# A change to a kernel

A Trainium2 kernel in Tile. Each change is traced through the code before it is run; then its result is given, and at the end why.

## The inputs

From the reference program:

~~~python
D_MODEL = 1024
BATCH = 1
SEQ = 256
DEPTH = 2
D_MIX = D_MODEL
GLA_HEADS = 4
GLA_DK = 64
GLA_DV = 128
GLA_QK = GLA_HEADS * GLA_DK
GLA_WIDTH = GLA_HEADS * GLA_DV
GLA_LOWRANK = 16
GLA_TAU = 16.0
GLA_CHUNK = 64
SSD_HEADS = 8
SSD_HEADDIM = 64
SSD_WIDTH = SSD_HEADS * SSD_HEADDIM
SSD_GROUPS = 2
SSD_STATE = 64
SSD_BC = SSD_GROUPS * SSD_STATE
SSD_CONV = 4
SSD_CONV_DIM = SSD_WIDTH + 2 * SSD_BC
SSD_CHUNK = 128
D_FF = 3584
N_EXPERTS = 8
TOP_K = 2
EPS = 1e-6
IN_SIZES = (GLA_QK, GLA_QK, GLA_WIDTH, GLA_WIDTH, GLA_LOWRANK,
            SSD_WIDTH, SSD_WIDTH, SSD_BC, SSD_BC, SSD_HEADS)
IN_SPLITS = [int(s) for s in np.cumsum(IN_SIZES)[:-1]]
D_IN_PROJ = int(sum(IN_SIZES))
kernel_name = "hybrid_gla_ssd_adaln_moe_trunk"
~~~

The reference program's inputs, by name, type and shape:

~~~text
x: float32 [1, 256, 1024]
c: float32 [1, 1024]
ada_w: float32 [2, 1024, 6144]
ada_b: float32 [2, 6144]
norm1_w: float32 [2, 1024]
w_in: float32 [2, 1024, 2840]
gla_a_w: float32 [2, 16, 256]
gla_a_b: float32 [2, 256]
gla_norm_w: float32 [2, 128]
conv_w: float32 [2, 4, 768]
conv_b: float32 [2, 768]
dt_bias: float32 [2, 8]
a_log: float32 [2, 8]
d_skip: float32 [2, 8]
ssd_norm_w: float32 [2, 512]
w_out: float32 [2, 1024, 1024]
norm2_w: float32 [2, 1024]
ffn_w_gate: float32 [1, 1024, 3584]
ffn_w_up: float32 [1, 1024, 3584]
ffn_w_down: float32 [1, 3584, 1024]
router_w: float32 [1, 1024, 8]
moe_w_gate: float32 [1, 8, 1024, 3584]
moe_w_up: float32 [1, 8, 1024, 3584]
moe_w_down: float32 [1, 8, 3584, 1024]
final_norm_w: float32 [1024]
~~~

## The kernel

This version passes the check below. Parts that the changes do not touch are left out, as marked.

~~~python
from collections import deque
from contextlib import ExitStack
import concourse.bass as bass
import concourse.tile as tile
from concourse import mybir
from concourse._compat import with_exitstack
F = mybir.dt.float32
R = mybir.dt.float32r
BF = mybir.dt.bfloat16
I32 = mybir.dt.int32
U32 = mybir.dt.uint32
AF = mybir.ActivationFunctionType
OP = mybir.AluOpType
AX = mybir.AxisListType
P = 128
D = 1024
DK = D // P
NL = 2
FF = 3584
FC = 512
NFC = FF // FC
NE = 8
EPS = 1e-6
RAW = 6
NH = 4
def dram(ap, offset, dims):
    return bass.AP(tensor=ap.tensor, offset=ap.offset + offset, ap=dims)
@with_exitstack
def trunk(ctx: ExitStack, tc: tile.TileContext, a: dict, out: bass.AP):
    nc = tc.nc
    pe, dve, act, pool, sp = nc.tensor, nc.vector, nc.scalar, nc.gpsimd, nc.sync
    const = ctx.enter_context(tc.tile_pool(name="const", bufs=1))
    wpool = ctx.enter_context(tc.tile_pool(name="wpool", bufs=NH))
    main = ctx.enter_context(tc.tile_pool(name="main", bufs=1))
    psum = ctx.enter_context(tc.tile_pool(name="psum", bufs=1, space=bass.MemoryType.PSUM))
    ctx.enter_context(tc.manual_schedule())
    uid = [0]
    def nm(s):
        uid[0] += 1
        return f"{s}_{uid[0]}"
    def ps_mm():
        return psum.tile([P, 512], F, name=nm("mm"), tag="mm", bufs=3)
    def ps_t():
        return psum.tile([P, 512], F, name=nm("pt"), tag="t", bufs=1)
    turn = [0]
    def ps_y(tag):
        return psum.tile([P, 512], F, name=nm("y"), tag=f"y{tag}", bufs=2)
    def ps_pair():
        turn[0] ^= 1
        return [ps_y(turn[0]), ps_y(turn[0])]
    def halves_of(t):
        return slice(t * P, (t + 1) * P)
    plan = []
    state = {"dma": 0, "next": 0, "part": None, "out": 0, "hold": False}
    extra, taken = [], {}
    raws, ready, later, sums = {}, deque(), deque(), deque()
    def w_item(view, shape):
        plan.append(("w", view, shape))
    def ada_item(l, j, i):
        plan.append(("ada", (l, j, i), [2, D]))
    def big(tag, shape, dt=F):
        return main.tile([P] + shape, dt, name=nm(tag), tag=tag)
    def lend(*tags):
        extra.extend(tags)
        pump()
    def pump():
        n = sum(1 for i in raws if i >= state["next"])
        while n < RAW + len(extra) and state["dma"] < len(plan):
            i = state["dma"]
            kind, what, shape = plan[i]
            state["dma"] += 1
            if kind == "bar":
                continue
            if kind == "ada":
                l, j, k = what
                view = a["ada_w"][l, k * 256:(k + 1) * 256, j * D:(j + 1) * D].rearrange("(k p) n -> p k n", p=P)
            elif kind == "adah":
                l, j, hf, k = what
                c0 = j * D + hf * 512
                view = a["ada_w"][l, k * 512:(k + 1) * 512, c0:c0 + 512].rearrange("(k p) n -> p k n", p=P)
            else:
                view = what
            if sum(1 for k in raws if taken.get(k) is None) < RAW:
                taken[i] = None
                r = wpool.tile([P] + shape, F, name=nm("raw"), tag="raw", bufs=RAW)
            else:
                taken[i] = next(g for g in extra if g not in [taken[k] for k in raws])
                r = big(taken[i], shape)
            if i == 1:
                load_x()
            if i > 8 and late:
                late.popleft()()
            sp.dma_start(r, view)
            raws[i] = r
            n += 1
    def split_half(r, shape, i):
        n = shape[0] // 2
        src = r[:, i * n:(i + 1) * n]
        h = wpool.tile([P, n] + shape[1:], R, name=nm("wh"), tag="wh", bufs=NH)
        act.activation(h, src, AF.Copy)
        lo = wpool.tile([P, n] + shape[1:], R, name=nm("wl"), tag="wl", bufs=NH)
        dve.tensor_tensor(lo, src, h.bitcast(F), op=OP.subtract)
        return i * n, n, h, lo
    def fill(limit=99):
        while limit and state["out"] < NH and state["next"] < len(plan):
            i = state["next"]
            kind, what, shape = plan[i]
            if kind == "bar":
                return
            r = raws[i]
            if kind == "w":
                if state["part"] is None:
                    ready.append(split_half(r, shape, 0))
                    state["part"] = 1
                    state["out"] += 1
                    limit -= 1
                    continue
                ready.append(split_half(r, shape, 1))
                state["part"] = None
                state["out"] += 1
                limit -= 1
            elif kind == "ada":
                ada_sum(*what, r)
            else:
                ada_half_sum(*what, r)
            state["next"] += 1
            del raws[i]
            pump()
    def pass_bar(limit=99):
        assert plan[state["next"]][0] == "bar"
        state["next"] += 1
        pump()
        fill(limit)
    def w_next():
        return ready.popleft()
    def w_done(n=1):
        state["out"] -= n
        if later:
            later.popleft()()
        if not state["hold"]:
            fill()
    first = main.tile([P, 512], F, name="first", tag="rt", bufs=2)
    prow, brow, c_rows, jp = first[:102, 0:P], first[:96, P:256], first[:DK, 256:384], first[:, 384:512].bitcast(I32)
    sp.dma_start(c_rows, a["c"].rearrange("b (k p) -> (b k) p", p=P))
    x = main.tile([P, 2, D], F, name="x")
    pool.iota(jp, pattern=[[1, P]], base=0, channel_multiplier=-1)
    ident = const.tile([P, P], F, name="ident")
    dve.tensor_scalar(ident, jp, 0.0, None, op0=OP.is_equal)
    mhalf = const.tile([P, 8], F, name="mhalf")
    pool.memset(mhalf, -0.5)
    ones = const.tile([P, 1], F, name="ones")
    pool.memset(ones, 1.0)
    dtb = const.tile([P, 3, NL, 8], F, name="dtb")
    gaw = const.tile([25, NL, 256], F, name="gaw")
    pool.memset(gaw, 0.0)
    rw = const.tile([P, DK, NE], F, name="rw")
    sw = const.tile([P, NL, DK, 24], F, name="sw")
    def load_x():
        for t in range(2):
            sp.dma_start(x[:, t, :], a["x"][0, t * P:(t + 1) * P, :])
    def small_loads():
        act.dma_start(brow, a["ada_b"].rearrange("l (s p) -> (l s) p", p=P))
        r0 = 0
        for name, n in (("norm1_w", 16), ("norm2_w", 16), ("gla_norm_w", 2), ("ssd_norm_w", 8), ("conv_b", 12)):
            act.dma_start(prow[r0:r0 + n, :], a[name].rearrange("l (k p) -> (l k) p", p=P))
            r0 += n
        act.dma_start(prow[r0:r0 + 48, :], a["conv_w"].rearrange("l w (k p) -> (l w k) p", p=P))
    small_loads()
    late = deque()
    def load_late(dst, src):
        late.append(lambda: sp.dma_start(dst, src))
    def load_sw(l):
        load_late(sw[:, l, :, 0:16], a["w_in"][l, :, 1536:1552].rearrange("(k p) n -> p k n", p=P))
        load_late(sw[:, l, :, 16:24], a["w_in"][l, :, 2832:2840].rearrange("(k p) n -> p k n", p=P))
    load_sw(0)
    for i, name in enumerate(("dt_bias", "a_log", "d_skip")):
        load_late(dtb[:, i], dram(a[name], 0, [[0, P], [8, NL], [1, 8]]))
    load_late(gaw[0:16], a["gla_a_w"].rearrange("l r d -> r l d"))
    load_late(gaw[24:25], a["gla_a_b"].rearrange("l (o d) -> o l d", o=1))
    load_sw(1)
    load_late(rw, a["router_w"][0].rearrange("(k p) e -> p k e", p=P))
    s_col = const.tile([P, DK], F, name="s_col")
    negA = const.tile([P, NL, 8], F, name="negA")
    pcol = const.tile([P, 102], F, name="pcol")
    bcol = const.tile([P, 2, 6, DK], F, name="bcol")
    mods = const.tile([P, NL, 6, DK], F, name="mods")
    msum = const.tile([P, NL, 6, DK], F, name="msum")
    pt = ps_t()
    pe.transpose(pt[:, :DK], c_rows, ident[:DK, :DK])
    act.activation(s_col, pt[:, :DK], AF.Silu)
    tri = const.tile([P, P], F, name="tri")
    dve.tensor_scalar(tri, jp, 0.0, None, op0=OP.is_ge)
    btri = const.tile([P, P], F, name="btri")
    dve.tensor_scalar(btri, jp, 0.0, 1.0 / 16.0, op0=OP.is_ge, op1=OP.mult)
    dve.memset(btri[0:64, 64:128], 0.0)
    bmask = btri.bitcast(I32)
    def pc(base, l, per, k):
        i = base + l * per + k
        return pcol[:, i:i + 1]
    def make_cols():
        p = ps_mm()
        pe.transpose(p[:, :102], prow, ident[:102, :102])
        pe.transpose(p[:, 128:224], brow, ident[:96, :96])
        act.activation(pcol, p[:, :102], AF.Copy)
        act.activation(bcol.rearrange("p l j k -> p (l j k)"), p[:, 128:224], AF.Copy)
    wide = {}
    accs = big("ada", [2, 2, 512])
    n_acc = [0]
    def ada_acc():
        n_acc[0] ^= 1
        return accs[:, n_acc[0]]
    def mult_add(acc, w, k):
        if k == 0:
            dve.tensor_scalar(acc, w, s_col[:, k:k + 1], None, op0=OP.mult)
        else:
            dve.scalar_tensor_tensor(acc, w, s_col[:, k:k + 1], acc, op0=OP.mult, op1=OP.add)
    def ada_cols(l, j, hf):
        ks = slice(4 * hf, 4 * hf + 4)
        p = ps_t()
        for k in range(4):
            pe.transpose(p[:, k * P:(k + 1) * P], wide[l, j][:, hf, k * P:(k + 1) * P], ident)
        junk = main.tile([P, 512], F, name=nm("rt"), tag="rt", bufs=2)
        for k in range(4):
            act.activation(junk[:, k * P:(k + 1) * P], p[:, k * P:(k + 1) * P], AF.Copy,
                           accum_out=msum[:, l, j, 4 * hf + k:4 * hf + k + 1])
        dve.tensor_tensor(mods[:, l, j, ks], msum[:, l, j, ks], bcol[:, l, j, ks], op=OP.add)
    def ada_half_sum(l, j, hf, i, r):
        if (l, j) not in wide:
            wide[l, j] = ada_acc()
        for kk in range(4):
            mult_add(wide[l, j][:, hf], r[:, kk], 4 * i + kk)
    def ada_half_cols(l, hf):
        ks = slice(4 * hf, 4 * hf + 4)
        p = ps_t()
        for j in (1, 0):
            for k in range(4):
                pe.matmul(p[:, 4 * j + k:4 * j + k + 1], wide[l, j][:, hf, k * P:(k + 1) * P], ones,
                          start=True, stop=True)
        dve.tensor_tensor(mods[:, l, 0:2, ks], p[:, 0:8].rearrange("p (j k) -> p j k", j=2), bcol[:, l, 0:2, ks],
                          op=OP.add)
    def ada_sum(l, j, i, r):
        if i == 0:
            ada_need(l, j - 2)
            wide[l, j] = ada_acc()
        acc = wide[l, j].rearrange("p h n -> p (h n)")
        for kk in range(2):
            mult_add(acc, r[:, kk], 2 * i + kk)
        if i == 3:
            sums.append(6 * l + j)
            later.extend([lambda: None] * 4)
            later.append(lambda: ada_cols(l, j, 0))
            later.append(lambda: (ada_cols(l, j, 1), sums.popleft()))
    def ada_need(l, j):
        while sums and sums[0] <= 6 * l + j:
            later.popleft()()
    def mm3(ps, xh, xl, wh, wl, start, stop):
        pe.matmul(ps, xh, wh, start=start, stop=False)
        pe.matmul(ps, xl, wh, start=False, stop=False)
        pe.matmul(ps, xh, wl, start=False, stop=stop)
    def row_bcast(col):
        row = main.tile([P, D], F, name=nm("row"), tag="row", bufs=1)
        for hf in range(2):
            p = ps_mm()
            for k in range(4):
                kk = hf * 4 + k
                pe.matmul(p[:, k * P:(k + 1) * P], col[:, kk:kk + 1].to_broadcast([P, P]), ident,
                          start=True, stop=True)
            act.activation(row[:, hf * 512:(hf + 1) * 512], p, AF.Copy)
        return row
    def rstd(ss, n, width):
        r = main.tile([P, n], F, name=nm("rs"), tag="rs", bufs=4)
        dve.tensor_scalar(r, ss, 1.0 / width, EPS, op0=OP.mult, op1=OP.add)
        pool.tensor_tensor(r, r, mhalf[:, 0:n], op=OP.pow)
        return r
    def row_stats(t):
        work = main.tile([P, 640], F, name=nm("xn"), tag="xn", bufs=2)
        ss = main.tile([P, 2], F, name=nm("ss"), tag="ss", bufs=2)
        def sq(hf):
            act.activation(work[:, P:], x[:, t, hf * 512:(hf + 1) * 512], AF.Square, accum_out=ss[:, hf:hf + 1])
        def finish():
            r = main.tile([P, 1], F, name=nm("rs"), tag="rs", bufs=4)
            dve.tensor_scalar(r, ss[:, 0:1], 1.0 / D, EPS, op0=OP.mult, op1=OP.add)
            dve.scalar_tensor_tensor(r, ss[:, 1:2], 1.0 / D, r, op0=OP.mult, op1=OP.add)
            pool.tensor_tensor(r, r, mhalf[:, 0:1], op=OP.pow)
            return r
        def diag(r):
            dve.tensor_scalar(work[:, :P], ident, r, None, op0=OP.mult)
            return work[:, :P]
        return sq, finish, diag
    def residual(y, row, t, hf):
        hs = slice(hf * 512, (hf + 1) * 512)
        tmp = main.tile([P, 512], F, name=nm("rt"), tag="rt", bufs=2)
        dve.tensor_tensor(tmp, y[hf], row[:, hs], op=OP.mult)
        dve.tensor_tensor(x[:, t, hs], x[:, t, hs], tmp, op=OP.add)
    def scaled(eng, tmp, src, scale, shift):
        for k in range(len(scale)):
            if eng is act and shift is None:
                act.activation(tmp[:, k], src[:, k], AF.Copy, scale=scale[k])
            elif eng is act:
                act.activation(tmp[:, k], src[:, k], AF.Identity, scale=scale[k], bias=shift[k])
            elif shift is None:
                dve.tensor_scalar(tmp[:, k], src[:, k], scale[k], None, op0=OP.mult)
            else:
                dve.tensor_scalar(tmp[:, k], src[:, k], scale[k], shift[k], op0=OP.mult, op1=OP.add)
    def split_tmp(src, scale):
        return main.tile([P, len(scale), src.shape[-1]], F, name=nm("sct"), tag="rt", bufs=2)
    def split_cols(dst_h, dst_l, src, scale, shift=None):
        tmp = split_tmp(src, scale)
        scaled(act, tmp, src, scale, shift)
        dve.tensor_copy(dst_h, tmp)
        dve.tensor_tensor(dst_l, tmp, dst_h.bitcast(F), op=OP.subtract)
    def split_pair(a0, a1, mid=None):
        tmps = [split_tmp(s_[2], s_[3]) for s_ in (a0, a1)]
        scaled(act, tmps[0], *a0[2:])
        scaled(dve, tmps[1], *a1[2:])
        if mid:
            mid()
        for i in (1, 0):
            act.activation((a0, a1)[i][0], tmps[i], AF.Copy)
        for i in (1, 0):
            dh, dl = (a0, a1)[i][:2]
            dve.tensor_tensor(dl, tmps[i], dh.bitcast(F), op=OP.subtract)
    def new_hT():
        h = main.tile([P, DK, 256], R, name=nm("hTh"), tag="hTh")
        lo = main.tile([P, DK, 256], R, name=nm("hTl"), tag="hTl")
        return h, lo
    def norm_cols(l, base, jsc, hf):
        am = main.tile([P, 4], F, name=nm("amh"), tag="amh", bufs=2)
        b0 = base + l * 8 + 4 * hf
        dve.scalar_tensor_tensor(am, mods[:, l, jsc, 4 * hf:4 * hf + 4], 1.0, pcol[:, b0:b0 + 4],
                                 op0=OP.add, op1=OP.mult)
        return am
    def transpose4(src, hf, p):
        for k in range(4):
            kk = 4 * hf + k
            pe.transpose(p[:, k * P:(k + 1) * P], src[:, kk * P:(kk + 1) * P], ident)
        return p.rearrange("p (k t) -> p k t", k=4)
    def norm_T(t, hf, dg, p):
        for k in range(4):
            kk = 4 * hf + k
            pe.matmul(p[:, k * P:(k + 1) * P], x[:, t, kk * P:(kk + 1) * P], dg, start=True, stop=True)
        return p.rearrange("p (k t) -> p k t", k=4)
    def norm_split(pvs, hT, t, ams, sh):
        ts_ = halves_of(t)
        split_pair(*[(hT[0][:, 4 * hf:4 * hf + 4, ts_], hT[1][:, 4 * hf:4 * hf + 4, ts_], pvs[hf],
                      [ams[hf][:, k:k + 1] for k in range(4)],
                      [sh[:, 4 * hf + k:4 * hf + k + 1] for k in range(4)]) for hf in range(2)])
    def down_part(ys, t, xT, part, first, last, hfs=(0, 1)):
        k, wh, wl = part
        for hf in hfs:
            hs = slice(hf * 512, (hf + 1) * 512)
            mm3(ys[t][hf], xT[0][:, k, halves_of(t)], xT[1][:, k, halves_of(t)], wh[:, 0, hs], wl[:, 0, hs],
                first, last)
    def last_parts(k0s):
        parts = []
        for k0 in k0s:
            for _ in range(2):
                k, n, wh, wl = w_next()
                parts.append((k0 + k, wh, wl))
        return parts
    def handoff(ys, row, xT, k0s, norm, t0_work):
        l, base, jsc, jsh = norm
        parts = last_parts(k0s)
        state["hold"] = True
        sq0, fin0, diag0 = row_stats(0)
        sq1, fin1, diag1 = row_stats(1)
        for hf in range(2):
# ... lines 368 to 376 left out
        for i, part in enumerate(parts):
            down_part(ys, 1, xT, part, False, i == 3, (1,))
            w_done()
            if i == 0:
                fill(1)
            if i == 1:
                pv = [norm_T(0, 0, dg0, ps_t()), norm_T(0, 1, dg0, ps_mm())]
            if i == 0:
                while later:
# ... lines 386 to 390 left out
        residual(ys[1], row, 1, 1)
        fill(1)
        sq1(1)
        r1 = fin1()
        fill(1)
        dg1 = diag1(r1)
        fill(1)
        state["hold"] = False
        pvs = []
# ... lines 400 to 402 left out
    am = const.tile([P, DK], F, name="am")
    rwa = const.tile([P, DK, NE], F, name="rwa")
    cst = const.tile([P, NE], F, name="cst")
    def router_consts():
        dve.scalar_tensor_tensor(am, mods[:, 1, 4], 1.0, pcol[:, 24:32], op0=OP.add, op1=OP.mult)
        dve.tensor_tensor(rwa, rw, am[:, :, None].to_broadcast([P, DK, NE]), op=OP.mult)
        p = ps_t()
        for k in range(DK):
            pe.matmul(p[:, :NE], mods[:, 1, 3, k:k + 1].to_broadcast([P, P]), rw[:, k], start=k == 0, stop=k == 7)
        dve.tensor_copy(cst, p[:, :NE])
    def wview(l, c0, c1, k0, k1):
        return a["w_in"][l, k0 * P:k1 * P, c0:c1].rearrange("(k p) n -> p k n", p=P)
    def tok_part(ps, hT, t, part, base=0):
        k0, n, wh, wl = part
        for k in range(n):
            kk = base + k0 + k
            mm3(ps, hT[0][:, kk, halves_of(t)], hT[1][:, kk, halves_of(t)], wh[:, k], wl[:, k], kk == 0, kk == 7)
    def quarters(pss):
        return [p[:, h * 256:(h + 1) * 256] for p in pss for h in range(2)]
    def col_part(pss, hT, part, base=0, shared=False):
        k0, n, wh, wl = part
        for ct, ps in enumerate(pss):
            cs = slice(ct * P, (ct + 1) * P)
            for k in range(n):
                kk = base + k0 + k
                mm3(ps, wh[:, k, cs], wl[:, k, cs], hT[0][:, kk], hT[1][:, kk],
                    kk == 0 and not (shared and ct % 2), kk == 7 and not (shared and ct % 2 == 0))
    def first_t0(pss, held):
        def go(hT, mid):
            pss.extend([ps_mm(), ps_mm()])
            for i in range(4):
                if i == 3:
                    mid()
                part = w_next()
                held.append(part)
                tok_part(pss[0], hT, 0, part, 4 * (i // 2))
        return go
    def first_rest(pss, held, hT):
        for i, part in enumerate(held):
            tok_part(pss[1], hT, 1, part, 4 * (i // 2))
            w_done()
    def mixer(l, mp, hT, pz, held):
        swh = mp.tile([P, DK, 24], R, name=nm("swh"), tag="swh")
        swl = mp.tile([P, DK, 24], R, name=nm("swl"), tag="swl")
        def small_split():
            act.activation(swh, sw[:, l], AF.Copy)
            dve.tensor_tensor(swl, sw[:, l], swh.bitcast(F), op=OP.subtract)
        def shared_part(pss, base):
            col_part(quarters(pss), hT, w_next(), base, shared=True)
            w_done()
        px, pq = None, []
        if l == 0:
            hT = new_hT()
            def norm_x(i, j, p):
                p = p.rearrange("p (k t) -> p k t", k=2)
                for k in range(2):
                    kk = 4 * i + 2 * j + k
                    for t in range(2):
                        pe.matmul(p[:, k, halves_of(t)], x[:, t, kk * P:(kk + 1) * P], dgs[t], start=True, stop=True)
                return p
            def norm_half(i, pv):
                am = norm_cols(0, 0, 1, i)
                args = []
                for j in range(2):
                    k0 = 4 * i + 2 * j
                    args.append((hT[0][:, k0:k0 + 2], hT[1][:, k0:k0 + 2], pv[j],
                                 [am[:, 2 * j + k:2 * j + k + 1] for k in range(2)],
                                 [mods[:, 0, 0, k0 + k:k0 + k + 1] for k in range(2)]))
                pass_bar(1)
                split_pair(*args)
                fill()
            def z_half(i):
                for _ in range(2):
                    part = w_next()
                    for t in range(2):
                        tok_part(pz[t], hT, t, part, 4 * i)
                    w_done()
            pv = [norm_x(0, j, ps_y(0)) for j in range(2)]
            ada_half_cols(0, 0)
            norm_half(0, pv)
            pz.extend([ps_mm(), ps_mm()])
            z_half(0)
            px = ps_pair()
            shared_part(px, 0)
            small_split()
            shared_part(px, 0)
            pq = ps_pair()
            shared_part(pq, 0)
            shared_part(pq, 0)
            pv = [norm_x(1, 0, ps_mm())]
            ada_half_cols(0, 1)
            pv.append(norm_x(1, 1, ps_t()))
            norm_half(1, pv)
            z_half(1)
        else:
            small_split()
            first_rest(pz, held, hT)
            px = ps_pair()
        psw = ps_t()
        for k in range(DK):
            mm3(psw[:24, :256], swh[:, k], swl[:, k], hT[0][:, k], hT[1][:, k], k == 0, k == 7)
        alrT = mp.tile([25, 256], F, name=nm("alrT"), tag="gm", bufs=1)
        pool.memset(alrT, 1.0)
        sz = mp.tile([P, 2, 512], F, name=nm("sz"), tag="sz")
        for t in range(2):
            act.activation(sz[:, t], pz[t], AF.Silu)
        dve.tensor_copy(alrT[0:24, :], psw[:24, :256])
        xin = big("xm", [2048])[:, :6 * 259].rearrange("p (c t) -> p c t", c=6)
        pool.memset(xin[:, :, 0:3], 0.0)
        kq = big("q4", [2, 4, 256])
        kep, qkT = kq[:, 0], kq[:, 1]
        pool.memset(kep, 0.0)
        qep = mp.tile([P, 2, 3, P], F, name=nm("qep"), tag="qep")
        pool.memset(qep, 0.0)
        att = []
        for t in range(2):
            z_t = mp.tile([P, 4, P], F, name=nm("attm"), tag=f"attm{t}")
            pool.memset(z_t, 0.0)
            att.append(z_t)
        ktt = mp.tile([P, 3, 256], F, name=nm("ktt"), tag="ktt")
        pool.memset(ktt, 0.0)
        s_pad = []
        for c in range(3):
            z_t = mp.tile([P, 4, P], F, name=nm("spad"), tag=f"spad{c}")
            pool.memset(z_t, 0.0)
            s_pad.append(z_t)
        s_ssd = mp.tile([P, 512], F, name=nm("sssd"), tag="sssd")
        pool.memset(s_ssd, 0.0)
        if l:
            shared_part(px, 0)
            shared_part(px, 0)
        shared_part(px, 4)
        p = ps_t()
        for t in range(2):
            pe.transpose(p[:, t * 32:t * 32 + 24], alrT[0:24, halves_of(t)], ident[:24, :24])
        dtt = mp.tile([P, 2, 8], F, name=nm("dtt"), tag="dtt")
        dve.tensor_tensor(dtt, p[:, :64].rearrange("p (t n) -> p t n", t=2)[:, :, 16:24],
                          dtb[:, 0, l][:, None, :].to_broadcast([P, 2, 8]), op=OP.add)
        shared_part(px, 4)
        for j in range(2):
            act.activation(xin[:, 2 * j:2 * j + 2, 3:259], px[j].rearrange("p (c t) -> p c t", c=2), AF.Copy)
        xce = big("xce", [8, 256])
        xc, eb = xce[:, 0:6], xce[:, 6:8]
        cb, cw = 42, 54
        def conv(ct):
            def w_(j):
                return pcol[:, cw + l * 24 + j * 6 + ct:cw + l * 24 + j * 6 + ct + 1]
            act.activation(xc[:, ct], xin[:, ct, 0:256], AF.Identity, scale=w_(0), bias=pc(cb, l, 6, ct))
            for j in range(1, 4):
                dve.scalar_tensor_tensor(xc[:, ct], xin[:, ct, j:j + 256], w_(j), xc[:, ct], op0=OP.mult, op1=OP.add)
# ... lines 553 to 568 left out
        bTp = mp.tile([P, 2, 256], F, name=nm("bTp"), tag="a2", bufs=3)
# ... lines 570 to 572 left out
        shared_part(pq, 4)
        pl = ps_t()
        for t in range(2):
            pe.matmul(pl[:, t * 256:(t + 1) * 256], alrT[:, halves_of(t)], gaw[:, l], start=True, stop=True)
        lfd = mp.tile([P, 528], F, name=nm("la"), tag="la")
        la = lfd[:, :512].rearrange("p (t d) -> p t d", t=2)
# ... lines 579 to 584 left out
        act.activation(lfd, lfd, AF.Exp, scale=-1.0)
        act.activation(lfd, lfd, AF.Ln, bias=ones[:, 0:1])
        dve.scalar_tensor_tensor(lf, pl, 0.0, lf, op0=OP.min, op1=OP.subtract)
        dve.scalar_tensor_tensor(dtt, dtt, 0.0, dta, op0=OP.max, op1=OP.add)
# ... lines 589 to 594 left out
        def x_tok(t, p):
            for ct in range(4):
                pe.transpose(p[:, ct * P:(ct + 1) * P], xc[:, ct, halves_of(t)], ident)
            act.activation(xtok[:, t], p, AF.Copy)
            dve.tensor_tensor(xdt[:, t].rearrange(h8, h=8), p.rearrange(h8, h=8),
                              dtt[:, t, :, None].to_broadcast([P, 8, 64]), op=OP.mult)
        def v_part(ps, base):
            part = w_next()
            for t in range(2):
                tok_part(ps[t], hT, t, part, base)
            w_done()
        ees = []
        def decay(t, pcb):
            pcb = [q.rearrange("p (h i) -> p h i", h=4) for q in pcb]
            for h in range(8):
                pe.matmul(pcb[h // 4][:, h % 4], dta[:, t, h:h + 1].to_broadcast([P, P]), tri, start=True, stop=True)
            if t == 0:
                both = big("q4", [2, 8, P])
# ... lines 613 to 622 left out
        def masked(t):
            gm = mp.tile([P, 2, P], F, name=nm("gm"), tag="gm", bufs=1)
            dve.tensor_tensor(gm, pGv[:, t], tri[:, None, :].to_broadcast([P, 2, P]), op=OP.mult)
            eev = ees[t].rearrange("p (g h) i -> p g h i", g=2)
            for g in range(2):
                dve.tensor_tensor(eev[:, g], eev[:, g], gm[:, g, None, :].to_broadcast([P, 4, P]), op=OP.mult)
        pv = [ps_mm(), ps_mm()]
        dec = mp.tile([P, 8], F, name=nm("dec"), tag="dec")
# ... lines 631 to 638 left out
        for dt_ in range(2):
            for t in range(2):
                pe.matmul(pbv[:, dt_, halves_of(t)], la[:, t, halves_of(dt_)], btri, start=True, stop=True)
        pcum = ps_t()
        pe.matmul(pcum[:, :16], tri, dta.rearrange("p t h -> p (t h)"), start=True, stop=True)
        x_tok(1, xp[1])
        blast = mp.tile([P, 2, 4], F, name=nm("bl"), tag="bl")
        dve.tensor_copy(blast, pbv[:, :, 63::64])
        cum = mp.tile([P, 2, 8], F, name=nm("cum"), tag="cum")
        dve.tensor_copy(cum, pcum[:, :16].rearrange("p (t h) -> p t h", t=2))
        act.activation(eb, pbv, AF.Exp)
        enb = mp.tile([P, 2, 256], F, name=nm("enb"), tag="a2", bufs=3)
        act.activation(enb, pbv, AF.Exp, scale=-1.0)
        qe = mp.tile([P, 2, 256], F, name=nm("qe"), tag="qe")
# ... lines 653 to 660 left out
        ktl = mp.tile([P, 2, 256], F, name=nm("ktl"), tag="a2", bufs=3)
# ... lines 662 to 665 left out
        ecum = mp.tile([P, 2, 8], F, name=nm("ecum"), tag="ecum")
# ... lines 667 to 669 left out
        for t in range(2):
            p = ap_[t]
            for h in range(4):
                pe.matmul(p[:, h * P:(h + 1) * P], kep[:, h, halves_of(t)], qe[:, h // 2, halves_of(t)],
                          start=True, stop=True)
            dve.copy_predicated(att[t], bmask[:, None, :].to_broadcast([P, 4, P]),
                                p.rearrange("p (h i) -> p h i", h=4))
# ... lines 677 to 679 left out
        for t in range(2):
            for g in range(2):
                pe.matmul(pGv[:, t, g], bTp[:, g, halves_of(t)], xc[:, 5, halves_of(t)], start=True, stop=True)
        v_part(pv, 4)
        v = mp.tile([P, 2, 512], F, name=nm("v"), tag="v")
# ... lines 685 to 688 left out
        def contrib(c, p):
            for dt_ in range(2):
                pe.matmul(p[:, dt_ * 256:(dt_ + 1) * 256], ktt[:, c, halves_of(dt_)],
                          v[:, c // 2, dt_ * 256:(dt_ + 1) * 256], start=True, stop=True)
            for dt_ in range(2):
                for b in range(2):
# ... lines 695 to 703 left out
        def gla_out(t, po):
            pov = po.rearrange(h8, h=4)
            inter = [c for c in (2 * t, 2 * t + 1) if c > 0]
            for h in range(4):
                pe.matmul(pov[:, h], att[t][:, h], v[:, t, h * P:(h + 1) * P], start=True, stop=False)
                for c in inter:
                    pe.matmul(pov[:, h], qep[:, h // 2, c - 1], s_pad[c - 1][:, h], start=False, stop=c == inter[-1])
            so = mp.tile([P, 4], F, name=nm("so"), tag="so", bufs=2)
            junk = main.tile([P, 4, P], F, name=nm("rt"), tag="rt", bufs=2)
# ... lines 713 to 718 left out
        def ssd_y(t, p):
            for h in range(8):
                pe.matmul(p[:, h * 64:(h + 1) * 64], ees[t][:, h], xdt[:, t, h * 64:(h + 1) * 64],
                          start=True, stop=True)
            yt = mp.tile([P, 512], F, name=nm("yt"), tag="a2", bufs=3)
            dve.tensor_tensor(yt.rearrange(h8, h=8), xtok[:, t].rearrange(h8, h=8),
                              dtb[:, 2, l, :, None].to_broadcast([P, 8, 64]), op=OP.mult)
            dve.tensor_tensor(yt, p, yt, op=OP.add)
            yts.append(yt)
        def ssd_norm(t):
            yt = yts[t]
            dve.tensor_tensor(yt, yt, sz[:, t], op=OP.mult)
            ss = mp.tile([P, 1], F, name=nm("yss"), tag="yss", bufs=2)
            act.activation(mg[:, t, 512:1024], yt, AF.Square, accum_out=ss)
            r = rstd(ss, 1, 512.0)
            dve.tensor_scalar(mg[:, t, 512:1024], yt, r, None, op0=OP.mult)
        p = ps_t()
        for t in range(2):
            n = P if t == 0 else 64
# ... lines 738 to 744 left out
        masked(0)
        p = ps_t()
        pe.transpose(p[:, :P], xc[:, 4, 0:P], ident)
        btok = mp.tile([P, P], F, name=nm("btok"), tag="gm", bufs=1)
        dve.tensor_copy(btok, p[:, :P])
        xdl = mp.tile([P, 512], F, name=nm("xdl"), tag="a2", bufs=3)
# ... lines 751 to 754 left out
        v_part(pg, 0)
        pst = ps_t()
        pe.matmul(pst, btok, xdl, start=True, stop=True)
        for g in range(2):
            ps_ = slice(g * 64, (g + 1) * 64)
# ... lines 760 to 768 left out
        pyi = ps_mm()
        pe.matmul(pyi, xc[:, 5, halves_of(1)], s_ssd, start=True, stop=True)
        yi = mp.tile([P, 512], F, name=nm("yi"), tag="a2", bufs=3)
        dve.tensor_tensor(yi.rearrange(h8, h=8), pyi.rearrange(h8, h=8),
# ... lines 773 to 780 left out
        sg = mp.tile([P, 2, 512], F, name=nm("sg"), tag="sg")
# ... lines 782 to 784 left out
        def merged_T(t, k0):
            ts_ = halves_of(t)
            cols = [pc(34, l, 4, k) if k0 else pc(32, l, 1, 0) for k in range(4)]
            split_cols(mT[0][:, k0:k0 + 4, ts_], mT[1][:, k0:k0 + 4, ts_], transpose4(mg[:, t], k0 // 4, ps_mm()), cols)
# ... lines 789 to 795 left out
        py = [ps_pair(), ps_pair()]
# ... lines 797 to 806 left out
    def down(ys, c, ths, mid=None):
        for i in range(4):
            if i == 2 and mid:
                mid()
            k, n, wh, wl = w_next()
            for t in range(len(ys)):
                down_part(ys, t, ths, (2 * (i // 2) + k, wh, wl), c == 0 and i == 0, False)
            w_done()
    def new_th(fp, width):
        th = fp.tile([P, 4, width], R, name=nm("fth"), tag="fth", bufs=2)
        tl = fp.tile([P, 4, width], R, name=nm("ftl"), tag="ftl", bufs=2)
        return th, tl
    def transp(h, ths, t, ps=ps_t):
        pv = transpose4(h, 0, ps())
        act.activation(ths[0][:, :, halves_of(t)], pv, AF.Copy)
        dve.tensor_tensor(ths[1][:, :, halves_of(t)], pv, ths[0][:, :, halves_of(t)].bitcast(F), op=OP.subtract)
    def tok_product(hT, nt):
        pss = [ps_mm() for _ in range(nt)]
        for i in range(4):
            part = w_next()
            for t in range(nt):
                tok_part(pss[t], hT, t, part, 4 * (i // 2))
            w_done()
        return pss
    def silu(fp, pss):
        s = fp.tile([P, len(pss), FC], F, name=nm("fsg"), tag="fsg", bufs=2)
        for i, p in enumerate(pss):
            act.activation(s[:, i], p, AF.Silu)
        return s
    def gated(s, pss):
        for i, p in enumerate(pss):
            dve.tensor_tensor(s[:, i], p, s[:, i], op=OP.mult)
    def dense(fp, hT, ys, first, at):
        def col_product():
            pss = [ps_mm(), ps_mm()]
            for i in range(4):
                col_part(quarters(pss), hT, w_next(), 4 * (i // 2), shared=True)
                w_done()
            return pss
# ... lines 846 to 850 left out
        for c in range(1, NFC):
            s = silu(fp, col_product())
            at(c)
            if c == 1:
                ths = new_th(fp, 256)
                for t in range(2):
                    transp(s0[:, t], ths, t, (ps_t, ps_mm)[t])
            gated(s, col_product())
            nxt = new_th(fp, 256)
# ... lines 860 to 865 left out
    def expert(fp, hT, y, at=None):
        pend = None
        at = at or (lambda c, pos: None)
        for c in range(NFC):
# ... lines 870 to 877 left out
            def mid():
                last.append(new_th(fp, P))
                transp(s[:, 0], last[0], 0)
            if pend is not None:
# ... lines 882 to 884 left out
        for hf in range(2):
# ... lines 886 to 891 left out
    def glu_items(wg, wu, wd, nt, each=None):
        def down(c):
            for i in range(2):
                f0 = c * FC + i * 256
                w_item(wd[f0:f0 + 256, :].rearrange("(k p) n -> p k n", p=P), [2, D])
                if each:
                    each()
        for c in range(NFC):
            for w in (wg, wu):
                for i in range(2):
                    w_item(w[i * 512:(i + 1) * 512, c * FC:(c + 1) * FC].rearrange("(k p) n -> p k n", p=P), [4, FC])
                    if each:
                        each()
            if c:
                down(c - 1)
        if nt == 2:
            down(NFC - 1)
        else:
            for hf in range(2):
                w_item(wd[(NFC - 1) * FC:, hf * 512:(hf + 1) * 512].rearrange("(k p) n -> p k n", p=P), [4, 512])
    def moe(mo, ys, row, mT):
        l = 1
        acc = mo.tile([P, 2, D], F, name="acc", tag="acc")
        lgT = mo.tile([NE, 256], F, name="lgT")
        lg = mo.tile([P, 2, 8], F, name="lg")
        mx = mo.tile([P, 2, 8], F, name="mx")
        ix = mo.tile([P, 2, 8], U32, name="ix")
        ixf = mo.tile([P, 2, 8], F, name="ixf")
        oh = mo.tile([P, 2, 2, 8], F, name="oh")
        pr = mo.tile([P, 2, 2], F, name="pr")
        mr = mo.tile([P, 2, 8], F, name="mr")
        mb = mo.tile([P, 2, 8], BF, name="mb")
        gates = mo.tile([P, 2, 8], F, name="gates")
        pos = mo.tile([P, 2, 8], F, name="pos")
        cnt = mo.tile([P, 8], F, name="cnt")
        cmx = mo.tile([P, 1], F, name="cmx")
        cmi = mo.tile([P, 1], I32, name="cmi")
        shc = mods[:, l, 3]
        strib = mo.tile([P, P], BF, name="strib")
        pool.tensor_tensor(strib, tri, ident, op=OP.subtract)
        onesb = mo.tile([P, P], BF, name="onesb")
        pool.memset(onesb, 1.0)
        iota_s = mo.tile([P, P], F, name="iota_s")
        pool.iota(iota_s, pattern=[[1, P]], base=0, channel_multiplier=0, allow_small_or_imprecise_dtypes=True)
        xT = big("xm", [DK, 256])
        def stat_T(t, hf, p):
            pv = transpose4(x[:, t], hf, p)
            ks = slice(4 * hf, 4 * hf + 4)
            act.activation(xT[:, ks, halves_of(t)], pv, AF.Copy)
        def logits(t, p, hf):
            for kk in range(4 * hf, 4 * hf + 4):
                pe.matmul(p[:NE, :P], rwa[:, kk], xT[:, kk, halves_of(t)], start=kk == 0, stop=kk == 7)
        def choose(t, p, r):
            dve.tensor_copy(lgT[:, halves_of(t)], p[:NE, :P])
            pe.transpose(p[:, 256:264], lgT[:, halves_of(t)], ident[:NE, :NE])
            dve.scalar_tensor_tensor(lg[:, t], p[:, 256:264], r, cst, op0=OP.mult, op1=OP.add)
            dve.max(mx[:, t], lg[:, t])
            dve.max_index(ix[:, t], mx[:, t], lg[:, t])
            dve.tensor_copy(ixf[:, t], ix[:, t])
            dve.tensor_tensor(oh[:, t], iota_s[:, None, :8].to_broadcast([P, 2, 8]),
                              ixf[:, t, 0:2, None].to_broadcast([P, 2, 8]), op=OP.is_equal)
            dve.tensor_tensor(mb[:, t], oh[:, t, 0], oh[:, t, 1], op=OP.add)
        parts = last_parts((0, 2))
        state["hold"] = True
        sq0, fin0, _ = row_stats(0)
        sq1, fin1, _ = row_stats(1)
        for hf in range(2):
# ... lines 959 to 968 left out
        for i, part in enumerate(parts):
            down_part(ys, 1, mT, part, False, i == 3, (1,))
            w_done()
            if i == 0:
                fill(1)
            if i == 1:
                stat_T(0, 0, ps_t())
                stat_T(0, 1, ps_mm())
        residual(ys[1], row, 1, 1)
# ... lines 978 to 980 left out
        for hf in range(2):
# ... lines 982 to 985 left out
        for hf in range(2):
# ... lines 987 to 989 left out
        fnw = [main.tile([P, 512], F, name=nm("fnw"), tag="xn", bufs=2) for _ in range(2)]
        for hf in range(2):
            pool.dma_start(fnw[hf], dram(a["final_norm_w"], hf * 512, [[0, P], [1, 512]]))
        pp = ps_mm()
        pe.matmul(pp[:, 0:8], strib, mb[:, 0], start=True, stop=True)
        pe.matmul(pp[:, 8:16], strib, mb[:, 1], start=True, stop=False)
        pe.matmul(pp[:, 8:16], onesb, mb[:, 0], start=False, stop=True)
        pe.matmul(pp[:, 16:24], onesb, mb[:, 0], start=True, stop=False)
        pe.matmul(pp[:, 16:24], onesb, mb[:, 1], start=False, stop=True)
        for t, r in enumerate((r0, r1)):
            dve.tensor_scalar(mr[:, t], mb[:, t], r, None, op0=OP.mult)
        dve.tensor_copy(pos, pp[:, 0:16].rearrange("p (t e) -> p t e", t=2))
        fill(1)
        def make_gates():
            dve.tensor_copy(cnt, pp[:, 16:24])
# ... lines 1005 to 1015 left out
        xgh = main.tile([P, 2, DK, P], R, name="xgh", tag="hTh")
        xgl = main.tile([P, 2, DK, P], R, name="xgl", tag="hTl")
        def slots(e, base):
            pm = mo.tile([P, 2, P], F, name=nm("pm"), tag="pm", bufs=2)
            if base:
                sl = mo.tile([P, 2], F, name=nm("sl"), tag="sl", bufs=2)
                dve.tensor_scalar(sl, pos[:, :, e], float(-base), None, op0=OP.add)
            for t in range(2):
                dve.tensor_scalar(pm[:, t], iota_s, sl[:, t:t + 1] if base else pos[:, t, e:e + 1], mr[:, t, e:e + 1],
                                  op0=OP.is_equal, op1=OP.mult)
            return pm
        def gather(pm, hf, ps, eng=act):
            p = ps()
            hs = slice(hf * 512, (hf + 1) * 512)
            for t in range(2):
                pe.matmul(p, pm[:, t], x[:, t, hs], start=t == 0, stop=t == 1)
            xs = mo.tile([P, 512], F, name=nm("xs"), tag="xs", bufs=2)
            if eng is act:
                act.activation(xs, p, AF.Copy)
            else:
                dve.tensor_copy(xs, p)
            return xs
        def gather_T(e, xs, hf, ps):
            pv = transpose4(xs, 0, ps())
            ks = slice(4 * hf, 4 * hf + 4)
            split_cols(xgh[:, e % 2, ks], xgl[:, e % 2, ks], pv, [am[:, 4 * hf + k:4 * hf + k + 1] for k in range(4)],
                       [shc[:, 4 * hf + k:4 * hf + k + 1] for k in range(4)])
        def slots_T(pm, ps=ps_t):
            pT = mo.tile([P, 2, P], R, name=nm("pT"), tag="pT", bufs=2)
            p = ps()
            for t in range(2):
                pe.transpose(p[:, t * P:(t + 1) * P], pm[:, t], ident)
            dve.tensor_scalar(pT, p[:, :256].rearrange("p (t s) -> p t s", t=2), 0.0, None, op0=OP.is_gt)
            return pT
        def y_split(y, hf, row=None):
            yh = mo.tile([P, 512], R, name=nm("yh"), tag="yh", bufs=2)
            yl = mo.tile([P, 512], R, name=nm("yl"), tag="yl", bufs=2)
            src = y[hf]
            if row is not None:
                src = main.tile([P, 512], F, name=nm("rt"), tag="rt", bufs=2)
                dve.tensor_tensor(src, y[hf], row[:, hf * 512:(hf + 1) * 512], op=OP.mult)
            act.activation(yh, src, AF.Copy)
            dve.tensor_tensor(yl, src, yh.bitcast(F), op=OP.subtract)
            return yh, yl
        def combine(e, pT, yhl, hf, first, dst, ps=ps_mm):
            hs = slice(hf * 512, (hf + 1) * 512)
            for t in range(2):
                p = ps()
                pe.matmul(p, pT[:, t], yhl[0], start=True, stop=False)
                pe.matmul(p, pT[:, t], yhl[1], start=False, stop=True)
                g = gates[:, t, e:e + 1]
                if first:
                    dve.tensor_scalar(dst[:, t, hs], p, g, None, op0=OP.mult)
                else:
                    dve.scalar_tensor_tensor(dst[:, t, hs], p, g, dst[:, t, hs], op0=OP.mult, op1=OP.add)
        def finisher():
            ss = mo.tile([P, 2, 2], F, name=nm("fss"), tag="fss")
            xf = mo.tile([P, 2, D], F, name=nm("xf"), tag="acc")
            def sq(hf):
                for t in range(2):
                    junk = main.tile([P, 512], F, name=nm("rt"), tag="rt", bufs=2)
                    act.activation(junk, xo[:, t, hf * 512:(hf + 1) * 512], AF.Square, accum_out=ss[:, t, hf:hf + 1])
            def weigh(hf):
                hs = slice(hf * 512, (hf + 1) * 512)
                for t in range(2):
                    dve.tensor_tensor(xf[:, t, hs], xo[:, t, hs], fnw[hf], op=OP.mult)
            def write():
                rs = []
                for t in range(2):
                    r = mo.tile([P, 1], F, name=nm("fr"), tag="fr", bufs=2)
                    dve.tensor_scalar(r, ss[:, t, 0:1], 1.0 / D, EPS, op0=OP.mult, op1=OP.add)
                    dve.scalar_tensor_tensor(r, ss[:, t, 1:2], 1.0 / D, r, op0=OP.mult, op1=OP.add)
                    pool.tensor_tensor(r, r, mhalf[:, 0:1], op=OP.pow)
                    rs.append(r)
                weigh(1)
                for t in range(2):
# ... lines 1092 to 1098 left out
        xs = [gather(pm, 0, ps_mm), gather(pm, 1, ps_mm, dve)]
        gather_T(0, xs[0], 0, ps_t)
        fill(1)
        gather_T(0, xs[1], 1, ps_mm)
        pT = slots_T(pm)
        state["hold"] = False
        fill()
        g2 = None
        prev = None
        for e in range(NE):
# ... lines 1109 to 1112 left out
            def free():
                return ps_y(other)
            def at(c, where):
                nonlocal g2
                if e == 0 and (c, where) == (0, "u"):
                    make_gates()
                if e == 0 and (c, where) == (1, "g"):
                    g2 = row_bcast(mods[:, l, 5])
                if prev is not None:
# ... lines 1122 to 1142 left out
                    t = c - 2
                    for hf in range(2):
                        hs = slice(hf * 512, (hf + 1) * 512)
                        dve.tensor_tensor(acc[:, t, hs], acc[:, t, hs], g2[:, hs], op=OP.mult)
                        dve.tensor_tensor(xo[:, t, hs], x[:, t, hs], acc[:, t, hs], op=OP.add)
            if e == NE - 2:
                extra.remove("xm")
            if final:
                xo = big("xm", [2, D])
            expert(mo, (xgh[:, e % 2], xgl[:, e % 2]), y, at=at)
            prev = (e, pT, y, nxt["y0"])
            pT = nxt.get("pT")
        sq, weigh, write = finisher()
        y1 = y_split(y, 1, g2)
        combine(NE - 1, prev[1], prev[3], 0, False, xo)
        sq(0)
        combine(NE - 1, prev[1], y1, 1, False, xo)
        sq(1)
        weigh(0)
        write()
        wg, wu, wd = a["moe_w_gate"][0], a["moe_w_up"][0], a["moe_w_down"][0]
        over = nc.values_load(cmi[0:1, 0:1], min_val=0, max_val=P)
        with tc.If(over > 0):
            for e in range(NE):
                pm = slots(e, P)
                for hf in range(2):
                    gather_T(e, gather(pm, hf, ps_mm), hf, ps_mm)
                pT = slots_T(pm)
                y = ps_pair()
                first_item = len(plan)
                glu_items(wg[e], wu[e], wd[e], 1)
                assert state["next"] == first_item
                pump()
                fill()
                expert(mo, (xgh[:, e % 2], xgl[:, e % 2]), y)
                for hf in range(2):
                    combine(e, pT, y_split(y, hf, g2), hf, False, xo)
            sq, weigh, write = finisher()
            for hf in range(2):
                sq(hf)
            weigh(0)
            write()
    ada_rest = deque((l, j, i) for l in range(NL) for j in range(6) for i in range(4) if l or j > 1)
    def ada_next():
        if ada_rest:
            ada_item(*ada_rest.popleft())
    def mixer_items(l):
        def w(c0, c1, i):
            w_item(wview(l, c0, c1, 4 * i, 4 * i + 4), [4, 512])
        def more(n=1):
            for _ in range(n if l == 0 else 0):
                ada_next()
        z, xs_, q, v, g = (1552, 2064), (2064, 2576), (0, 512), (512, 1024), (1024, 1536)
        if l == 0:
            for j in (1, 0):
                for i in range(2):
                    plan.append(("adah", (0, j, 0, i), [4, 512]))
            plan.append(("bar", None, None))
            w(*z, 0)
            w(*xs_, 0)
            for i in range(2):
                plan.append(("adah", (0, 1, 1, i), [4, 512]))
            w(*q, 0)
            for i in range(2):
                plan.append(("adah", (0, 0, 1, i), [4, 512]))
            plan.append(("bar", None, None))
            w(*z, 1)
            w(*xs_, 1)
        else:
            for c in (z, xs_):
                for i in range(2):
                    w(*c, i)
        more()
        w_item(wview(l, 2576, 2832, 0, 8), [8, 256])
        for c, ns in ((q, (0, 0)), (v, (1, 1)), (g, (2, 2))):
            for i in range(2):
                if l or c is not q or i:
                    w(*c, i)
                more(ns[i])
        for k0, n in ((4, 3), (6, 2), (0, 0), (2, 0)):
            w_item(a["w_out"][l, k0 * P:(k0 + 2) * P, :].rearrange("(k p) n -> p k n", p=P), [2, D])
            more(n)
        if l == 0:
            assert ada_rest[0] == (0, 5, 0), ada_rest[0]
    mixer_items(0)
    cnt_ = [0]
    def each():
        if cnt_[0] % 6 < 4:
            ada_next()
        cnt_[0] += 1
    glu_items(a["ffn_w_gate"][0], a["ffn_w_up"][0], a["ffn_w_down"][0], 2, each)
    assert not ada_rest, len(ada_rest)
    mixer_items(1)
    for e in range(NE):
        glu_items(a["moe_w_gate"][0, e], a["moe_w_up"][0, e], a["moe_w_down"][0, e], 1)
    pump()
    dgs = []
    for t in range(2):
        sq, fin, diag = row_stats(t)
        sq(0)
        sq(1)
        dgs.append(diag(fin()))
    fill()
    make_cols()
    with tc.tile_pool(name="mix0", bufs=1) as mp:
        py, g1, mT = mixer(0, mp, None, [], [])
    with tc.tile_pool(name="ffn", bufs=1) as fp:
        pss, held = [], []
        hT = handoff(py, g1, mT, (0, 2), (0, 16, 4, 3), first_t0(pss, held))
        ys = [ps_pair(), ps_pair()]
        g2 = [None]
        def at(c):
            if c == NFC - 1:
                g2[0] = row_bcast(mods[:, 0, 5])
        ths = dense(fp, hT, ys, (pss, held), at)
        while later:
            later.popleft()()
        lend("ada")
        pz, held = [], []
        hT = handoff(ys, g2[0], ths, (0, 2), (1, 0, 1, 0), first_t0(pz, held))
    with tc.tile_pool(name="mix1", bufs=1) as mp:
        py, g1, mT = mixer(1, mp, hT, pz, held)
    with tc.tile_pool(name="moe", bufs=1) as mo:
        moe(mo, py, g1, mT)
_INS = ["x", "c", "ada_w", "ada_b", "norm1_w", "w_in", "gla_a_w", "gla_a_b", "gla_norm_w", "conv_w", "conv_b",
        "dt_bias", "a_log", "d_skip", "ssd_norm_w", "w_out", "norm2_w", "ffn_w_gate", "ffn_w_up", "ffn_w_down",
        "router_w", "moe_w_gate", "moe_w_up", "moe_w_down", "final_norm_w"]
def kernel(**inputs):
    import numpy as np
    import concourse.bacc as bacc
    from concourse.bass_utils import run_bass_kernel_spmd
    nc = bacc.Bacc("TRN2", target_bir_lowering=False, num_devices=1)
    arrays, aps = {}, {}
    for name in _INS:
        v = np.ascontiguousarray(inputs[name])
        arrays["in_" + name] = v
        aps[name] = nc.dram_tensor("in_" + name, v.shape, mybir.dt.from_np(v.dtype), kind="ExternalInput").ap()
    o = nc.dram_tensor("out_0", (1, 256, D), F, kind="ExternalOutput").ap()
    with tile.TileContext(nc) as tc:
        trunk(tc, aps, o)
    r = run_bass_kernel_spmd(nc, [arrays], core_ids=[0])
    return r.results[0]["out_0"]
~~~

## The check

Each version is built for the chip and then run in the instruction-level simulator with its race detector on. The run must end, and the outputs must be finite and agree with the reference within bounds. A version can fail by a data race, a semaphore race, a deadlock, NaN or inf, wrong values, a read of memory that it has not written, or a refusal by the build. The simulator fills memory that was never written with NaN and refuses most reads of bytes that still belong to an earlier tile. Tile gives a tile its slot at its first write; tiles of one tag take their slots in the order in which the code first writes them, while other ready work may be reordered; a deadlock over slots is found when the kernel is built. The race detector takes semaphore waits and drains, with what follows from them, as order. Queue order serves between TensorE's matmuls and transposes, except in the row-tile case below; on another engine it does not order a compute instruction's write after an earlier compute instruction's read, whatever the distance. It also counts as data races, when nothing orders them, two engines on one PSUM bank and 32-partition quadrant, reads included; two matmuls from different row tiles of one tiling mode into one bank and quadrant; and two Pool instructions in which different Q7 cores both read or both write the same 16 partitions, the cores being counted from each operand's start partition. A wait on an engine's compute instruction covers its earlier compute instructions. Most reads of SBUF or PSUM bytes last written under another tensor's name are refused, padding included.

## Change 1, to the kernel above

~~~diff
--- before.py
+++ after.py
@@ -86,9 +86,9 @@
             else:
                 taken[i] = next(g for g in extra if g not in [taken[k] for k in raws])
                 r = big(taken[i], shape)
-            if i == 1:
+            if i == 2:
                 load_x()
-            if i > 8 and late:
+            if i > 9 and late:
                 late.popleft()()
             sp.dma_start(r, view)
             raws[i] = r
@@ -229,13 +229,12 @@
             wide[l, j] = ada_acc()
         for kk in range(4):
             mult_add(wide[l, j][:, hf], r[:, kk], 4 * i + kk)
-    def ada_half_cols(l, hf):
+    def ada_half_colsum(l, j, hf, p):
+        for k in range(4):
+            pe.matmul(p[:, 4 * j + k:4 * j + k + 1], wide[l, j][:, hf, k * P:(k + 1) * P], ones, start=True, stop=True)
+    def ada_half_cols(l, hf, p):
         ks = slice(4 * hf, 4 * hf + 4)
-        p = ps_t()
-        for j in (1, 0):
-            for k in range(4):
-                pe.matmul(p[:, 4 * j + k:4 * j + k + 1], wide[l, j][:, hf, k * P:(k + 1) * P], ones,
-                          start=True, stop=True)
+        ada_half_colsum(l, 0, hf, p)
         dve.tensor_tensor(mods[:, l, 0:2, ks], p[:, 0:8].rearrange("p (j k) -> p j k", j=2), bcol[:, l, 0:2, ks],
                           op=OP.add)
     def ada_sum(l, j, i, r):
@@ -478,7 +477,9 @@
                         tok_part(pz[t], hT, t, part, 4 * i)
                     w_done()
             pv = [norm_x(0, j, ps_y(0)) for j in range(2)]
-            ada_half_cols(0, 0)
+            pc_ = ps_t()
+            ada_half_colsum(0, 1, 0, pc_)
+            ada_half_cols(0, 0, pc_)
             norm_half(0, pv)
             pz.extend([ps_mm(), ps_mm()])
             z_half(0)
@@ -488,9 +489,11 @@
             shared_part(px, 0)
             pq = ps_pair()
             shared_part(pq, 0)
+            pc_ = ps_t()
+            ada_half_colsum(0, 1, 1, pc_)
             shared_part(pq, 0)
             pv = [norm_x(1, 0, ps_mm())]
-            ada_half_cols(0, 1)
+            ada_half_cols(0, 1, pc_)
             pv.append(norm_x(1, 1, ps_t()))
             norm_half(1, pv)
             z_half(1)
@@ -1197,7 +1200,8 @@
             for j in (1, 0):
                 for i in range(2):
                     plan.append(("adah", (0, j, 0, i), [4, 512]))
-            plan.append(("bar", None, None))
+                    if (j, i) in ((1, 0), (0, 1)):
+                        plan.append(("bar", None, None))
             w(*z, 0)
             w(*xs_, 0)
             for i in range(2):
@@ -1236,13 +1240,14 @@
     for e in range(NE):
         glu_items(a["moe_w_gate"][0, e], a["moe_w_up"][0, e], a["moe_w_down"][0, e], 1)
     pump()
+    fill()
     dgs = []
     for t in range(2):
         sq, fin, diag = row_stats(t)
         sq(0)
         sq(1)
         dgs.append(diag(fin()))
-    fill()
+    pass_bar()
     make_cols()
     with tc.tile_pool(name="mix0", bufs=1) as mp:
         py, g1, mT = mixer(0, mp, None, [], [])
~~~

### Trace

1. The hunks, in order.
- `pump`: `load_x()` moves from plan index 1 to 2; late loads start at `i > 9`. Touches `x`, `sw`, `dtb`, `gaw`, `rw`.
- `ada_half_cols` is split; `ada_half_colsum` writes columns `4*j..4*j+3` of a PSUM tile passed in (tag `t`, `bufs=1`).
- First half of `mixer(0)`: `pc_ = ps_t()`, sums for j=1, then j=0 and the add.
- Second half: a new `pc_`, with the j=1 sums placed between the two `shared_part(pq, 0)`.
- `mixer_items`: a bar after (j,i)=(1,0) and after (0,1), instead of one after the loop.
- Start: `fill()` before `row_stats`, `pass_bar()` after it.

2. The new plan for l=0. Index 0 adah(j1,h0,i0), 1 bar, 2 adah(j1,h0,i1), 3 adah(j0,h0,i0), 4 adah(j0,h0,i1), 5 bar, 6 z0, 7 xs0, 8 and 9 adah(j1,h1,i0/i1), 10 q0, 11 and 12 adah(j0,h1,i0/i1), 13 bar, 14 z1, 15 xs1. There are three bars. The callers of `pass_bar` are the new one at the start and one in each of the two `norm_half` calls: three as well.

3. Is `x` still loaded before `row_stats` reads it? Index 1 is now a bar and takes `continue` before the test. Index 2 is a real item and meets `if i == 2: load_x()`. The first `pump()` with `RAW = 6` issues indices 0, 2, 3, 4, 6, 7, so `load_x` is traced there, ahead of `sq(0)`. It runs once, since `state["dma"]` only grows.

4. The new early `fill()`. `next`=0, `ada_half_sum(0,1,0,0,r)`: `wide[0,1] = ada_acc()` gives `accs[:, 1]`; `mult_add` with k=0 writes, k=1..3 accumulate. `s_col` was written by `act.activation(s_col, pt[:, :DK], AF.Silu)` at setup. `next`=1, `pump` issues 8, and `fill` returns at the bar. The early call needs nothing that is written later.

5. `pass_bar()` after `row_stats`. `plan[1]` is a bar, so the assert holds. `next`=2; `pump` counts raws {2,3,4,6,7,8}, n=6, and issues nothing. `fill` runs item 2 (k=4..7 of j1, issues 9), item 3 (`wide[0,0]` = `accs[:, 0]`, issues 10 with late load 1), item 4 (issues 11, late load 2), then stops at bar 5. Both `wide[0,1][:,0]` and `wide[0,0][:,0]` hold all 8 terms when the mixer starts. The state equals the old one with every index moved by one, which is why `i > 8` became `i > 9`: q0 remains the first item that pops a late load.

6. First `pc_`. Matmuls write columns 4..7 (j=1), then 0..3 (j=0), each `[128,1]` with `start=True, stop=True`. The Trainium skill, PSUM — Partial Sum Buffer, states that such a first matmul clears the written-bits of the bank but leaves the data, and warns only about two open accumulating groups. Nothing accumulates here, so the add reads `p[:, 0:8]` with all eight columns written under that one tile. `bcol` comes from `make_cols()`, traced before the mixer.

7. `norm_half(0)` and after, with `NH = 4`. `pass_bar(1)`: `plan[5]` is a bar; `next`=6; z0 half a, `out`=1. `fill()`: z0 half b (`out`=2, issues 12, late 3), xs0 a and b (`out`=4, passes bar 13, issues 14, late 4), `next`=8. In `z_half(0)` the first `w_done` makes `out`=3 and `fill` runs items 8 and 9 (issuing 15 and 16, late 5 and 6), then q0 half a, `out`=4. The second `w_done` brings q0 half b, `next`=11, issues 17 with late 7.

8. Do the late loads come in time? The order is `sw` l0 twice, `dtb` three times, `gaw` twice, `sw` l1 twice, `rw`. `small_split()` reads `sw[:, 0]`, filled by late 1 and 2 in step 5. `dtb` is complete at late 5 and `gaw` at late 7, both before the end of `z_half(0)`, ahead of `dtt` and `pl`. The other three follow at items 18 to 20, long before layer 1.

9. Is `wide[0,1][:,1]` complete when the moved j=1 sums read it? Items 8 and 9 were summed in the first `w_done` of `z_half(0)` (step 7), with k=0..7. The moved `ada_half_colsum(0, 1, 1, pc_)` is traced after that, and Tile adds the VectorE to TensorE wait. The first `shared_part(px, 0)` makes `out`=3 and `fill` runs items 11 and 12, so `wide[0,0][:,1]` is complete before `ada_half_cols(0, 1, pc_)`. `fill` then halts at bar 13, so no `ada_sum` reuses `accs` before `norm_half(1)`, whose `pass_bar(1)` finds `plan[13]` a bar.

10. Does anything else take the single `t` slot while the second `pc_` is live? Between its first write and its last read stand `shared_part(pq, 0)`, `norm_x(1, 0, ps_mm())` and the j=0 sums. In `w_done`, `later` is empty, because only `ada_sum` fills it and none has run; `fill` returns at the bar. So no `ada_cols` with its `ps_t()` falls inside. The first `pc_` was released by its add in step 6. The next `ps_t()` in `norm_x(1, 1, ...)` follows the add, which depends only on `pc_` and `bcol`. No cycle forms over tag `t`.

11. Bank conflicts. `pc_` has its own bank, apart from `px`, `pq` (tags `y1`, `y0`) and `mm`; the count stays 3+1+2+2 = 8. The inserted `start=True` matmuls clear bits only in that bank, so the open groups in `pq` and `px` keep theirs. The neighbours of the four moved matmuls are full 128-row matmuls, with no row tiling. VectorE reads `pc_` once, after all eight writes. The third `mm` slot for `norm_x(1, 0)` is taken beside `pz[0]`, `pz[1]`, after `make_cols` released its tile.

12. Could `tc.manual_schedule()` deadlock on the new queue order? VectorE runs item 0's four ops, waiting on the DMAs of `c_rows` and item 0; then `finish` and `diag`, waiting on `x`, whose DMAs stand on the sync queue after item 0 and before item 2. Item 8 waits for item 0's `raw` slot, freed by those first four ops; it stands behind `load_x` on that queue. Items 9, 10, 11 wait for slots of 2, 3, 4, freed by VectorE ops that need only earlier DMAs. Every wait points backward in trace order.

13. SBUF gains no tile, and tag `xn` (`bufs=2`) holds the same two `work` tiles. The left-out lines of dense and expert use `fill` with `next` past 13, where the plan is only shifted.

14. Weighing. The three bars meet three `pass_bar` calls at indices 1, 5 and 13, and the loads of `x` and the late constants precede their readers. The riskiest new access is `ada_half_colsum(0, 1, 1, pc_)` reading `wide[0,1][:,1]` early while holding the only `t` bank. It is closed by the `fill()` in the first `w_done()` of `z_half(0)` and by `if kind == "bar": return`, which keeps `ada_sum` out. The version is expected to pass.

Verdict before the run: it passes the check (chance of passing: 92 in 100).

### Result

The version passed the check.

## Why change 1 passed

A near version read memory that it had not written, or went out of bounds:

~~~text
RuntimeError: Attempt to read data for sbuf tensor x_71 (id: 7) accessed memory that's uninitialized
~~~

From that version to this one:

~~~diff
--- before.py
+++ after.py
@@ -87,7 +87,7 @@
                 taken[i] = next(g for g in extra if g not in [taken[k] for k in raws])
                 r = big(taken[i], shape)
-            if i == 1:
+            if i == 2:
                 load_x()
-            if i > 8 and late:
+            if i > 9 and late:
                 late.popleft()()
             sp.dma_start(r, view)
~~~

The fragile place is `pump`, where loads are keyed to plan indices. The change appends a bar after (j, i) = (1, 0), so `plan[1]` becomes a bar and each later item moves up by one. The rule comes from the code: `if kind == "bar": continue` stands before the index test, so a hook keyed to a bar's index never runs.

`load_x` is the only printed DMA into `x`. With `if i == 2: load_x()` it hangs on adah (0, 1, 0, 1), the same item as before. The first `pump()` issues items 0, 2, 3, 4, 6, 7, so `x` is loaded before `row_stats` reads it.

The near version kept `if i == 1`. That line stands in the original kernel too, where index 1 was a real item. Beside the new bar it never fires, and the message reports a read of `x_71` as uninitialized. The message names no reader; likely it is the `AF.Square` activation in `sq(0)`.

`i > 9` keeps q0, now index 10, as the first item to pop `late`. Keeping `i > 8` would only start those loads one item earlier, likely harmless; no run of that alone is shown.

The moved column sums hold because items 8 and 9 are summed in the first `w_done()` of `z_half(0)`.

On a chip. No chip run of this version is shown, and a pass in the simulator leaves that open.

The trace in hindsight. Step 3 decided it: index 1 takes `continue`, and index 2 meets `load_x()`. The near run confirms that risk, which step 14 did not rank as the riskiest.

Step 6 is false in "warns only about two open accumulating groups": the Trainium skill, PSUM — Partial Sum Buffer, also warns of a group whose first matmul lacks the first flag, and of seeds written by VectorE or ScalarE. Neither applies to these eight `start=True, stop=True` matmuls.

Step 13 rested on left-out lines of dense and expert; step 12 assumed that `tc.manual_schedule()` keeps trace order. The pass settles that the build and the simulator found no deadlock and no failed `pass_bar` assert.

To carry over. When an entry is inserted into a work list whose loop has hooks keyed to literal indices, renumber the list and check that each hook still lands on an entry that reaches it, past any early `continue`.
